# A change to a kernel

A Trainium2 kernel in raw Bass. Each change is traced through the code before it is run; then its result is given, and at the end why.

## The inputs

From the reference program:

~~~python
D_MODEL = 1024
BATCH = 1
SEQ = 512
DEPTH = 1
N_MIXERS = 2
EPS = 1e-6
DSW_PATTERNS = ((128, 1), (512, 4), (2048, 16))
DSW_GROUPS = len(DSW_PATTERNS)
DSW_HEADS = 16
DSW_HEAD_DIM = D_MODEL // DSW_HEADS
DSW_IN_DIM = 3 * DSW_GROUPS * DSW_HEADS * DSW_HEAD_DIM
GLA_HEADS = 4
GLA_DK = D_MODEL // 2
GLA_DV = D_MODEL
GLA_HK = GLA_DK // GLA_HEADS
GLA_HV = GLA_DV // GLA_HEADS
GLA_GATE_RANK = 16
GLA_TAU = 16.0
GLA_CHUNK = 64
GLA_SPLITS = (GLA_DK, 2 * GLA_DK, 2 * GLA_DK + GLA_DV, 2 * GLA_DK + GLA_DV + GLA_GATE_RANK)
GLA_IN_DIM = 2 * GLA_DK + 2 * GLA_DV + GLA_GATE_RANK
FFN_DIM = 2816
CONV_WIDTH = 3
N_ATTN_LAYERS = (DEPTH + 1) // N_MIXERS
N_GLA_LAYERS = DEPTH // N_MIXERS
kernel_name = "hybrid_dilated_attn_gla_convffn_adaln"
_drawn_inputs = setup_inputs
def setup_inputs(seed: int = 0) -> dict:
    key = jax.random.key(seed)
    ks = jax.random.split(key, 20)
    D, F = D_MODEL, FFN_DIM
    def nrm(k, shape, scale):
        return jax.random.normal(k, shape, jnp.float32) * scale
    return {
        "x": nrm(ks[0], (BATCH, SEQ, D), 1.0),
        "c": nrm(ks[1], (BATCH, D), 1.0),
        "w_ada": nrm(ks[2], (DEPTH, D, 6 * D), 0.5 * D ** -0.5),
        "b_ada": nrm(ks[3], (DEPTH, 6 * D), 0.01),
        "norm_mix": 1.0 + nrm(ks[4], (DEPTH, D), 0.01),
        "norm_ffn": 1.0 + nrm(ks[5], (DEPTH, D), 0.01),
        "attn_w_in": nrm(ks[6], (N_ATTN_LAYERS, D, DSW_IN_DIM), D ** -0.5),
        "attn_w_out": nrm(ks[7], (N_ATTN_LAYERS, D, D), D ** -0.5),
        "gla_w_in": nrm(ks[8], (N_GLA_LAYERS, D, GLA_IN_DIM), D ** -0.5),
        "gla_w_gate": nrm(ks[9], (N_GLA_LAYERS, GLA_GATE_RANK, GLA_DK), GLA_GATE_RANK ** -0.5),
        "gla_b_gate": nrm(ks[10], (N_GLA_LAYERS, GLA_DK), 0.01),
        "gla_norm": 1.0 + nrm(ks[11], (N_GLA_LAYERS, GLA_HV), 0.01),
        "gla_w_out": nrm(ks[12], (N_GLA_LAYERS, GLA_DV, D), GLA_DV ** -0.5),
        "ffn_w_up": nrm(ks[13], (DEPTH, D, 2 * F), D ** -0.5),
        "ffn_conv_w": nrm(ks[14], (DEPTH, CONV_WIDTH, F), CONV_WIDTH ** -0.5),
        "ffn_conv_b": nrm(ks[15], (DEPTH, F), 0.01),
        "ffn_w_down": nrm(ks[16], (DEPTH, F, D), F ** -0.5),
        "norm_final": 1.0 + nrm(ks[17], (D,), 0.01),
    }
def setup_inputs(seed=0):
    import zlib
    import numpy as np
    out = dict(_drawn_inputs(seed))
    spreads = {}
    factors = {'b_ada': 6.331, 'norm_mix': 8.0, 'norm_ffn': 8.0, 'ffn_conv_b': 8.0, 'norm_final': 5.746}
    for name, (base, spread) in spreads.items():
        noise = np.random.default_rng([zlib.crc32(name.encode()), seed]).standard_normal(out[name].shape)
        drawn = base * np.exp(spread * noise) if base else spread * noise
        out[name] = __import__('jax').numpy.asarray(drawn.astype(out[name].dtype))
    for name, factor in factors.items():
        out[name] = (out[name] * factor).astype(out[name].dtype)
    return out
~~~

## The kernel

This version passes the check below. Parts that the changes do not touch are left out, as marked.

~~~python
from contextlib import ExitStack
import concourse.bass as bass
from concourse import mybir
F32 = mybir.dt.float32
F32R = mybir.dt.float32r
ACT = mybir.ActivationFunctionType
ALU = mybir.AluOpType
AX = mybir.AxisListType
P = 128
T = 512
D = 1024
KT = D // P
NT = T // P
# ... lines 14 to 18 left out
HALF = T // 2
QUAD = 32
EPS = 1e-6
SCORE_SCALE = float(E) ** -0.5
MASKED = -3.0e38
ROOT_STEPS = 6
# ... lines 25 to 32 left out
MOD = 6 * KT
MIDDLE = (2, 6)
MOD1 = 2 * KT
ADA1 = ((0, 2), (2, 4), (4, 6), (6, 8))
# ... lines 37 to 49 left out
def decoder_layer(nc, x, c, w_ada, b_ada, norm_mix, norm_ffn, attn_w_in, attn_w_out,
# ... lines 51 to 60 left out
    with ctx:
        def tensor(scope, name, shape, dt=F32):
            return scope.enter_context(nc.sbuf_tensor(name, shape, dt))
        def sem(name):
            return ctx.enter_context(nc.semaphore(name))
        xT = tensor(ctx, "xT", [P, KT, T])
# ... lines 67 to 71 left out
        mask = tensor(ctx, "mask", [P, 2, HALF])
# ... lines 73 to 75 left out
        mod = tensor(ctx, "mod", [P, MOD])
        gain = tensor(ctx, "gain", [P, 2, KT])
# ... lines 78 to 91 left out
        probs = tensor(scope_a, "probs", [P, 2, 2, NT, HALF])
# ... lines 93 to 98 left out
        hh = tensor(scope_a, "hh", [P, KT, T], F32R)
        hl = tensor(scope_a, "hl", [P, KT, T], F32R)
        scope_a.close()
        scope_s = ExitStack()
        ada1 = tensor(scope_s, "ada1", [P, 2, KT, D // 2])
        acc1 = tensor(scope_s, "acc1", [P, MOD1 * P])
        x_nat = tensor(scope_s, "x_nat", [P, NT, D])
        xr_nat = tensor(scope_s, "xr_nat", [P, NT, D])
        xr = tensor(scope_s, "xr", [P, KT, T])
# ... lines 108 to 120 stand in the diff
        act_h = tensor(scope_f, "act_h", [P, FT, T], F32R)
        act_l = tensor(scope_f, "act_l", [P, FT, T], F32R)
        gate_in = tensor(scope_f, "gate_in", [P, T])
        gate = tensor(scope_f, "gate", [P, T])
        scope_f.close()
        scope_g = ExitStack()
        tensor(scope_g, "below_act_h", [P, (2 + 1 + 1 + 2 + 2 * KT) * T])
        wh_first = tensor(scope_g, "wh_first", [P, 2, KT, P], F32R)
        wl_first = tensor(scope_g, "wl_first", [P, 2, KT, P], F32R)
        scope_g.close()
        scope_e = ExitStack()
        out_n = tensor(scope_e, "out_n", [P, NT, D])
        nfin = tensor(scope_e, "nfin", [P, D])
        scope_e.close()
        banks = [ctx.enter_context(nc.psum_tensor(f"bank{i}", [P, T], F32)) for i in range(8)]
        proj, score, turn, o_acc = banks[0:2], banks[2:4], banks[4:6], banks[6:8]
# ... lines 137 to 143 stand in the diff
        cond_step, mod_step = sem("cond_step"), sem("mod_step")
        acc1_step, weighted, pool_acc1_step = sem("acc1_step"), sem("weighted"), sem("pool_acc1_step")
        start_turned = sem("start_turned")
        start_taken = sem("start_taken")
# ... lines 148 to 153 stand in the diff
        hh_done, hl_done = sem("hh_done"), sem("hl_done")
        mod1_done, mod1_taken = sem("mod1_done"), sem("mod1_taken")
        same_done = sem("same_done")
        h_ready, l_ready = sem("h_ready"), sem("l_ready")
        strip_done, strip_taken = sem("strip_done"), sem("strip_taken")
        tail_done = sem("tail_done")
        acc_step = sem("acc_step")
        y_done = sem("y_done")
        turned = [sem("turned0"), sem("turned1")]
        turn_taken = [sem("turn_taken0"), sem("turn_taken1")]
        scored, masked, nmax_done, exp_done = sem("scored"), sem("masked"), sem("nmax_done"), sem("exp_done")
        swapped, mix_dve, mix_act = sem("swapped"), sem("mix_dve"), sem("mix_act")
        scaled, pv_done = sem("scaled"), sem("pv_done")
        oa_copied, o_summed, oh_done, ol_done = sem("oa_copied"), sem("o_summed"), sem("oh_done"), sem("ol_done")
        x1_done = sem("x1_done")
        scores_seen, strip_seen = sem("scores_seen"), sem("strip_seen")
        fraw_in = [sem(f"fraw_in{i}") for i in range(FRAW)]
        fh_ready, fl_ready, fstrip_done = sem("fh_ready"), sem("fl_ready"), sem("fstrip_done")
        tap2_done, tap1_done, tap0_done = sem("tap2_done"), sem("tap1_done"), sem("tap0_done")
        gate_done, gated, act_h_done, act_l_done = sem("gate_done"), sem("gated"), sem("act_h_done"), sem("act_l_done")
        x2_done, nat_done, ssq_done, rstd_step, out_done, root_o_done, stored = (
            sem("x2_done"), sem("nat_done"), sem("ssq_done"), sem("rstd_step"), sem("out_done"),
            sem("root_o_done"), sem("stored"))
        gained, out_a_done = sem("gained"), sem("out_a_done")
# ... lines 178 to 192 left out
        out_banks = banks[0:OUT_AHEAD]
        fill_steps = [(o, t) for o in range(OUT_AHEAD) for t in range(KT - 1)]
        X1_STEPS = ([(o, slice(0, T)) for o in range(OUT_AHEAD)] +
                    [(o, slice(HALF * hf, HALF * (hf + 1))) for hf in range(2) for o in range(OUT_AHEAD, OUT_STRIPS)])
        def start_bank(c):
            return banks[(5, 6, 7, 4)[c]]
# ... lines 199 to 204 stand in the diff
            return isinstance(n, int) and n == 0
        def is_last(n):
            return isinstance(n, int) and n == PAIRS - 1
        def qkv_bank(n, par, s):
            return banks[2] if is_first(n) and s == 2 else proj[(par + s) % 2]
# ... lines 210 to 213 left out
                return None
            if is_first(n) and h < 8:
                return h // 2 + 3 if h < 6 else None
            return h // 2 + 2
# ... lines 218 to 224 stand in the diff
            return slice(at, at + n) if isinstance(at, int) else bass.ds(at, n)
        def bodies(eng, body):
            body(0, 0, True, False)
            with eng.Fori(0, (PAIRS - 2) // 2) as m:
# ... lines 229 to 232 left out
        def p_blocks(j):
            tiles = (2 * (j % 2), 2 * (j % 2) + 1)
            return [(b, part) for b in tiles for part in range(2) if not (j == 0 and b == 0 and part == 0)]
        def tile_of(t, f):
            at = slice(f, f + 1) if isinstance(f, int) else bass.ds(f, 1)
# ... lines 238 to 276 left out
        def _(sp):
            sp.dma_start(cond[:, 0, :], c_cols).then_inc(c_in, 16)
            for i in range(NT):
                sp.dma_start(x_nat[:, i, :], x_rows[i]).then_inc(x_in[i], 16)
            ada1_src = ada[:, :, 0:MOD1 * P].rearrange("p t (g n) -> p t g n", g=2)
            def load_ada1(c):
# ... lines 283 to 293 stand in the diff
            load_ada1(0)
            load_first(0)
            load_first(1)
            load_ada1(1)
# ... lines 298 to 300 left out
            def load_strips(n, first):
                for s in range(RING if first else 0, STRIPS):
                    kind, g = strip_of(s)
                    at = {"q": 0, "k": 1, "v": 2}[kind] * GROUPS * D + g * D
                    src = w_qkv[:, :, columns(sp, at + P * n, P)]
                    ada_loads = (4, 7) if first else (2, 5)
                    if s in ada_loads:
                        half = ada_loads.index(s)
                        src_ada = ada[:, half * KT // 2:(half + 1) * KT // 2, columns(sp, MOD1 * P + T * n, T)]
                    sp.wait_ge(h_ready, STRIPS * n + s - RING + 1)
                    sp.wait_ge(l_ready, STRIPS * n + s - RING + 1)
                    if at == 0:
                        sp.sem_inc(strip_seen, 1)
                    sp.dma_start(raw[:, s % RING], src).then_inc(raw_in[s % RING], 16)
                    if s in ada_loads:
# ... lines 316 to 322 stand in the diff
                load_strips(n, False)
            for o in range(OUT_STRIPS):
                g = QKV_STRIPS + o
                sp.wait_ge(h_ready, g - RING + 1)
                sp.wait_ge(l_ready, g - RING + 1)
                sp.dma_start(raw[:, g % RING], w_o[:, :, P * o:P * (o + 1)]).then_inc(raw_in[g % RING], 16)
            def up_columns(f, u):
                return w_up[:, :, columns(sp, FF * u + P * f, P)]
            for j in range(FRAW):
                sp.wait_ge(h_ready, QKV_STRIPS + OUT_STRIPS - 1 + j)
                sp.wait_ge(l_ready, QKV_STRIPS + OUT_STRIPS - 1 + j)
                sp.dma_start(raw[:, j], up_columns(0, j)).then_inc(fraw_in[j], 16)
            with sp.Fori(1, FT) as f:
                for u in range(2):
                    src = up_columns(f, u)
                    sp.wait_ge(fh_ready, 2 * f + u - FRAW + 1)
                    sp.wait_ge(fl_ready, 2 * f + u - FRAW + 1)
                    sp.dma_start(raw[:, u], src).then_inc(fraw_in[u], 16)
            with sp.Fori(0, FT // 2) as m:
                for u in range(2):
                    j = UP_STRIPS + 2 * m + u
                    src = w_down[columns(sp, 2 * m + u, 1)].rearrange("a p n -> p (a n)")
                    sp.wait_ge(fh_ready, j - FRAW + 1)
                    sp.wait_ge(fl_ready, j - FRAW + 1)
                    sp.dma_start(raw[:, u].rearrange("p t n -> p (t n)"), src).then_inc(fraw_in[u], 16)
            sp.wait_ge(act_l_done, FT)
            sp.wait_ge(fstrip_done, UP_STRIPS)
            sp.dma_start(nfin[:], norm_final.partition_broadcast(P)).then_inc(nfin_in, 16)
            for i in range(NT):
                for m, done in ((i, out_a_done), (i + NT, out_done)):
                    sp.wait_ge(done, i + 1)
                    sp.dma_start(out_rows[i][:, T * (m // 4):T * (m // 4 + 1)], out_part(out_n, m)).then_inc(stored, 16)
            sp.wait_ge(stored, 16 * 2 * NT)
        @block.gpsimd
        def _(pool):
            nc.gpsimd.memset(ident[:], 0.0).then_inc(const_done, 1)
            nc.gpsimd.memset(ones[:], 1.0).then_inc(const_done, 1)
            nc.gpsimd.memset(mask[:], 0.0).then_inc(const_done, 1)
            nc.gpsimd.memset(same[:], 0.0).then_inc(const_done, 1)
            pool.wait_ge(const_done, 4)
            nc.gpsimd.affine_select(out=ident[:], in_=ident[:], compare_op=ALU.not_equal, fill=1.0, base=0,
                                    pattern=[[-1, P]], channel_multiplier=1).then_inc(const_done, 1)
            view = same[:].rearrange("p (a i) -> p a i", i=4)
            nc.gpsimd.affine_select(out=view, in_=view, compare_op=ALU.not_equal, fill=1.0, base=0,
                                    pattern=[[0, P // 4], [-1, 4]], channel_multiplier=1).then_inc(const_done, 1)
            pool.wait_ge(const_done, 6)
            for r in range(4):
                if r:
                    pool.wait_ge(const_done, 6 + 2 * r)
                part = mask[QUAD * r:QUAD * (r + 1), 0]
                nc.gpsimd.affine_select(out=part[:, 0:P], in_=part[:, 0:P], compare_op=ALU.is_ge, fill=MASKED,
                                        base=-r, pattern=[[1, P]], channel_multiplier=-4).then_inc(const_done, 1)
                nc.gpsimd.affine_select(out=part[:, P:HALF], in_=part[:, P:HALF], compare_op=ALU.is_ge, fill=MASKED,
                                        base=r, pattern=[[-1, P]], channel_multiplier=4).then_inc(const_done, 1)
            pool.wait_ge(const_done, 14)
            for g in range(2):
                part = mask[:, 1, P * g:P * (g + 1)]
                nc.gpsimd.affine_select(out=part, in_=part, compare_op=ALU.is_ge, fill=MASKED,
                                        base=0, pattern=[[-1, P]], channel_multiplier=1).then_inc(const_done, 1)
            pool.wait_ge(norm_step, ROOT_STEPS)
            for i in (2, 3):
                nc.gpsimd.tensor_scalar(xr_nat[:, i], x_nat[:, i], root[:, ROOT_STEPS, i:i + 1], 0.0, ALU.mult, ALU.add
                                        ).then_inc(pool_xr_done, 1)
            part = acc1[:, 2 * P * ADA1[1][0]:2 * P * ADA1[1][1]]
            for t in range(1, KT):
                pool.wait_ge(weighted, t + 1)
                if t >= 2:
                    pool.wait_ge(pool_acc1_step, t - 1)
# ... lines 391 to 404 stand in the diff
            for i in range(NT):
                pe.wait_ge(x_in[i], 16)
            for t in range(KT):
                if t >= 4:
                    pe.wait_ge(start_taken, t - 3)
                for i in range(NT):
                    last = nc.tensor.transpose(banks[t % 4][:, P * i:P * (i + 1)], x_nat[:, i, P * t:P * (t + 1)], ident[:])
                last.then_inc(start_turned, 1)
            pe.wait_ge(rows_in, 5 * 16)
            nc.tensor.transpose(banks[4][:, 0:ROWS_A], rows_a[:], ident[0:ROWS_A, 0:ROWS_A])
            nc.tensor.transpose(banks[4][:, P:P + ROWS_B], rows_b[:], ident[0:ROWS_B, 0:ROWS_B]).then_inc(start_turned, 1)
            nc.tensor.matmul(banks[7][:, 0:P], same[:], same[:], start=True, stop=True).then_inc(same_done, 1)
            pe.wait_ge(xr_done, 2)
            pe.wait_ge(pool_xr_done, 2)
            for t in range(KT):
                pe.wait_ge(start_taken, KT + 2 + t - 3 if t >= 4 else KT - 3 + t)
                for i in range(NT):
                    last = nc.tensor.transpose(banks[t % 4][:, P * i:P * (i + 1)], xr_nat[:, i, P * t:P * (t + 1)], ident[:])
                last.then_inc(start_turned, 1)
            def start_modulation(c):
                lo, hi = ADA1[c]
                if c == 1:
                    pe.wait_ge(pool_acc1_step, KT - 1)
                else:
                    pe.wait_ge(acc1_step, KT * max(c, 1))
                for i in range(2 * (hi - lo)):
                    at = P * (2 * lo + i)
                    last = nc.tensor.transpose(start_bank(c)[:, P * i:P * (i + 1)], acc1[:, at:at + P],
                                               ident[:])
                last.then_inc(mod1_done, 1)
            def start_strips(tiles):
                for s, t in [(s, t) for t in tiles for s in range(RING)]:
# ... lines 437 to 443 stand in the diff
                    nc.tensor.matmul(bank[:], wl[:, s, t], hh[:, t], start=(t == 0), stop=False)
                    nc.tensor.matmul(bank[:], wh[:, s, t], hh[:, t], start=False, stop=False)
# ... lines 446 to 454 stand in the diff
                    nc.tensor.matmul(bank[:], wh[:, slot, t], xh[:, t], start=False, stop=False)
                    last = nc.tensor.matmul(bank[:], wh[:, slot, t], xl[:, t], start=False, stop=(t == KT - 1))
                return last
            def make_scores(n, par, d):
# ... lines 459 to 461 left out
                side, tiles = d // 2, (2 * (d % 2), 2 * (d % 2) + 1)
                for b in tiles:
                    at = HALF * (b % 2)
                    if side == 0:
                        lo = P * max(b - 1, 0)
                        for hd in range(2):
                            e = slice(E * hd, E * (hd + 1))
                            last = nc.tensor.matmul(score[hd][:, at + (P if b == 0 else 0):at + HALF],
                                                    q_t[e, par, 0, P * b:P * (b + 1)],
                                                    k_t[e, par, 0, lo:P * (b + 1)], start=True, stop=True)
                    else:
                        for g in (1, 2):
                            for hd in range(2):
                                e = slice(E * hd, E * (hd + 1))
# ... lines 476 to 529 left out
            def sum_squares(hf):
                pe.wait_ge(sq_added, OUT_STRIPS - 1 + (OUT_STRIPS - OUT_AHEAD) * hf)
# ... lines 532 to 535 left out
            def spread_root(hf):
                pe.wait_ge(diag_done, 2 * (hf + 1))
# ... lines 538 to 584 left out
            for hf in range(2):
                tokens = slice(HALF * hf, HALF * (hf + 1))
                for o in range(OUT_AHEAD, OUT_STRIPS):
                    if hf == 0:
                        pe.wait_ge(l_ready, QKV_STRIPS + o + 1)
                    pe.wait_ge(x1_done, o - OUT_AHEAD + 1 if hf == 0 else o + 1)
                    out_tiles(o, range(KT), tokens).then_inc(tail_done, 1)
                    if hf == 1 and o == OUT_AHEAD:
                        sum_squares(0)
                    if hf == 1 and o == OUT_STRIPS - 2:
                        spread_root(0)
            pe.wait_ge(fl_ready, 2)
            for hf in range(2):
                tokens = slice(HALF * hf, HALF * (hf + 1))
                for t in range(KT):
                    if hf == 0 and t == 3:
# ... lines 601 to 607 stand in the diff
                        last = nc.tensor.matmul(banks[j][:, tokens], wh_first[:, j, t], fl[:, t, tokens],
                                                start=False, stop=(t == KT - 1))
                        if hf == 1 and t == KT - 1:
                            last.then_inc(fstrip_done, 1)
            def up(i):
                for w in range(2):
                    for u in range(2):
# ... lines 615 to 621 left out
                        bank, slot = banks[2 * w + u], 2 * w + u
                        for t in range(KT):
                            nc.tensor.matmul(bank[:], wl[:, slot, t], fh[:, t], start=(t == 0), stop=False)
                            nc.tensor.matmul(bank[:], wh[:, slot, t], fh[:, t], start=False, stop=False)
                            last = nc.tensor.matmul(bank[:], wh[:, slot, t], fl[:, t], start=False, stop=(t == KT - 1))
# ... lines 627 to 666 left out
        def _(act):
# ... lines 668 to 673 left out
            nc.scalar.activation(cond[:, 1], cond[:, 0], ACT.Exp, scale=-1.0).then_inc(cond_step, 1)
# ... lines 675 to 678 left out
            act.wait_ge(const_done, 4)
# ... lines 680 to 684 left out
            for t in range(KT):
                act.wait_ge(start_turned, t + 1)
                nc.scalar.activation(xT[:, t], banks[t % 4][:], ACT.Copy).then_inc(start_taken, 1)
            act.wait_ge(start_turned, KT + 1)
            nc.scalar.activation(cols_a[:], banks[4][:, 0:ROWS_A], ACT.Copy).then_inc(start_taken, 1)
            nc.scalar.activation(cols_b[:], banks[4][:, P:P + ROWS_B], ACT.Copy).then_inc(start_taken, 1)
            for t in range(KT):
                act.wait_ge(start_turned, KT + 2 + t)
                nc.scalar.activation(xr[:, t], banks[t % 4][:], ACT.Copy).then_inc(start_taken, 1)
# ... lines 694 to 704 left out
            def weigh_ada1(t):
                act.wait_ge(ada1_in[4 + t // 2], 32)
                for k in (t, t + 1):
                    nc.scalar.activation(ada1_slice(1, k), ada1_slice(1, k), ACT.Copy, scale=cond[:, 4, k:k + 1]
                                         ).then_inc(weighted, 1)
            def start_high(c):
                act.wait_ge(mod_step, 2 * (c + 1))
                for t in range(*ADA1[c]):
# ... lines 713 to 728 stand in the diff
                act.wait_ge(turned[1], turns_before(n) + use + 1)
                nc.scalar.activation(dst, turn[1][:], ACT.Copy).then_inc(turn_taken[1], 1)
            def body(n, par, project, attend):
                before = 2 if project else 0
                for h in range(HALVES):
# ... lines 734 to 749 left out
                    if attend:
                        if h in SCORE_AT:
# ... lines 752 to 754 left out
                            for b in (2 * (d % 2), 2 * (d % 2) + 1):
                                for hd in range(2):
                                    tile = probs[:, hd, side, b, (P if d == 0 and b == 0 else 0):HALF]
                                    last = nc.scalar.activation(tile, tile, ACT.Exp, bias=nmax[:, side, b, hd:hd + 1],
                                                                scale=SCORE_SCALE, accum_out=stat[:, side, b, 1, hd:hd + 1])
                            last.then_inc(exp_done, 1)
                        if h == 8:
                            act.wait_ge(mix_dve, MIX_STEPS * (n - 1) + 3)
                            nc.scalar.activation(mix[:, 3:5], mix[:, 1:3], ACT.Exp, scale=SCORE_SCALE).then_inc(mix_act, 1)
# ... lines 764 to 778 left out
            def square(e):
                o, tokens = X1_STEPS[e]
                act.wait_ge(x1_done, e + 1)
                if e >= 3:
                    act.wait_ge(sq_added, e - 2)
                nc.scalar.activation(sq2[:, e % 2, tokens] if e else sq_sum[:], xT[:, o, tokens], ACT.Square
# ... lines 785 to 796 stand in the diff
            for e in range(4, 8):
                square(e)
                if e == 5:
                    split_first(split_h, 0, fh_ready, wh)
# ... lines 801 to 824 left out
            def up(i):
                for w in range(2):
                    f = 2 * i + w
                    for u in range(2):
# ... lines 829 to 832 left out
                        if u == 1:
                            act.wait_ge(fstrip_done, j)
                            nc.scalar.activation(gate_in[:], banks[2 * w][:], ACT.Identity, bias=tap(3, f),
                                                 scale=tap(2, f)).then_inc(tap2_done, 1)
# ... lines 837 to 854 left out
            for i in range(NT):
                act.wait_ge(gained, NT)
                act.wait_ge(rstd_step, 3 * (i // 2) + 3)
                nc.scalar.activation(out_part(out_n, i), out_part(out_n, i), ACT.Copy,
                                     scale=root[:, ROOT_STEPS, 2 * NT + i:2 * NT + i + 1]).then_inc(out_a_done, 1)
        @block.vector
        def _(dve):
            dve.wait_ge(cond_step, 1)
            nc.vector.tensor_scalar(cond[:, 2], cond[:, 1], 1.0, None, ALU.add).then_inc(cond_step, 1)
# ... lines 864 to 866 left out
            nc.vector.tensor_tensor(cond[:, 4], cond[:, 0], cond[:, 3], ALU.mult).then_inc(cond_step, 1)
            dve.wait_ge(cond_step, 4)
            def accumulate(c):
                lo, hi = ADA1[c]
# ... lines 871 to 877 stand in the diff
                    else:
                        dve.wait_ge(acc1_step, KT * max(c - 1, 0) + t)
                        nc.vector.scalar_tensor_tensor(part, ada1_slice(c, t), cond[:, 4, t:t + 1], part,
                                                       ALU.mult, ALU.add).then_inc(acc1_step, 1)
            def add_square(e):
                tokens = X1_STEPS[e][1]
# ... lines 884 to 886 left out
                nc.vector.tensor_tensor(sq_sum[:, tokens], sq_sum[:, tokens], sq2[:, e % 2, tokens], ALU.add
                                        ).then_inc(sq_added, 1)
            def inverse_root(q, sums, lo, hi):
                v, y, r = root[:, 1, lo:hi], root[:, 3, lo:hi], root[:, ROOT_STEPS, lo:hi]
                nc.vector.tensor_scalar(v, sums, 1.0 / D, EPS, ALU.mult, ALU.add).then_inc(norm_step, 1)
# ... lines 892 to 894 left out
                nc.vector.tensor_tensor(root[:, 4, lo:hi], y, y, ALU.mult).then_inc(norm_step, 1)
                dve.wait_ge(norm_step, ROOT_STEPS * q + 3)
                nc.vector.tensor_tensor(root[:, 5, lo:hi], root[:, 4, lo:hi], v, ALU.mult).then_inc(norm_step, 1)
                dve.wait_ge(norm_step, ROOT_STEPS * q + 4)
                nc.vector.tensor_scalar(root[:, 0, lo:hi], root[:, 5, lo:hi], -0.5, 1.5, ALU.mult, ALU.add
                                        ).then_inc(norm_step, 1)
                dve.wait_ge(norm_step, ROOT_STEPS * q + 5)
                nc.vector.tensor_tensor(r, y, root[:, 0, lo:hi], ALU.mult).then_inc(norm_step, 1)
                dve.wait_ge(norm_step, ROOT_STEPS * (q + 1))
            dve.wait_ge(row_squares, NT)
            inverse_root(0, root[:, 0, 0:NT], 0, NT)
# ... lines 906 to 918 stand in the diff
            def split_qkv(n, s):
                split_l(h_ready, STRIPS * n + s + 1, raw[:, s % RING], wh[:, qkv_slot(n, s)],
                        wl[:, qkv_slot(n, s)], l_ready)
            dve.sem_inc(masked, 1)
            dve.sem_inc(o_summed, 1)
            def start_gains(c):
                lo, hi = ADA1[c]
                dve.wait_ge(mod1_done, c + 1)
                nc.vector.tensor_reduce(of_tiles(mod_raw, lo, hi),
                                        start_bank(c)[:].rearrange("p (g t n) -> p g t n", g=2, n=P), AX.X, ALU.add
# ... lines 929 to 931 left out
                nc.vector.tensor_tensor(of_tiles(mod, lo, hi), of_tiles(mod_raw, lo, hi), of_tiles(cols_a, lo, hi), ALU.add
                                        ).then_inc(mod_step, 1)
                dve.wait_ge(mod_step, 2 * c + 1)
                nc.vector.scalar_tensor_tensor(gain[:, 0, lo:hi], mod[:, KT + lo:KT + hi], 1.0,
                                               cols_a[:, MOD + lo:MOD + hi], ALU.add, ALU.mult).then_inc(mod_step, 1)
                dve.wait_ge(mod_step, 2 * (c + 1))
            def start_tiles(c):
# ... lines 939 to 948 stand in the diff
            accumulate(0)
            split_qkv(0, 0)
# ... lines 951 to 956 stand in the diff
            start_gains(2)
            accumulate(3)
            start_gains(3)
            start_tiles(3)
            def take_turn(n, use, dst):
                dve.wait_ge(turned[0], turns_before(n) + use + 1)
                nc.vector.tensor_copy(dst, turn[0][:]).then_inc(turn_taken[0], 1)
            def mask_scores(n, d):
# ... lines 965 to 967 left out
                for b in (2 * (d % 2), 2 * (d % 2) + 1):
                    lo = P if d == 0 and b == 0 else 0
                    for hd in range(2):
                        last = nc.vector.tensor_tensor_reduce(
                            probs[:, hd, side, b, lo:HALF], score[hd][:, HALF * (b % 2) + lo:HALF * (b % 2 + 1)],
                            mask[:, side, lo:HALF], 1.0, MASKED, ALU.add, ALU.max, stat[:, side, b, 0, hd:hd + 1])
# ... lines 974 to 976 left out
                nc.vector.tensor_scalar(nmax[:, side, b:b + 2], stat[:, side, b:b + 2, 0], -SCORE_SCALE, None,
                                        ALU.mult).then_inc(nmax_done, 1)
            def weigh(units):
                for u in units:
                    hd, j = u % 2, u // 2
                    side = j // 2
                    for b in (2 * (j % 2), 2 * (j % 2) + 1):
                        tile = probs[:, hd, side, b, (P if j == 0 and b == 0 else 0):HALF]
                        last = nc.vector.tensor_scalar(tile, tile, mix[:, 5, side, b, hd:hd + 1], None, ALU.mult)
                    last.then_inc(scaled, 1)
            def body(n, par, project, attend):
                before = 2 if project else 0
                for h in range(HALVES):
# ... lines 990 to 1014 left out
                    if attend:
                        if h in SCORE_AT:
                            mask_scores(n, SCORE_AT[h])
                        if h == 8:
# ... lines 1019 to 1028 left out
                            nc.vector.tensor_tensor(mix[:, 1], stat[:, :, :, 0], mix[:, 0], ALU.subtract).then_inc(mix_dve, 1)
                            nc.vector.tensor_tensor(mix[:, 2], swap[:, ::-1, :, 0], mix[:, 0],
                                                    ALU.subtract).then_inc(mix_dve, 1)
                        if h == 9:
                            dve.wait_ge(mix_act, n)
                            nc.vector.tensor_tensor(mix[:, 5], stat[:, :, :, 1], mix[:, 3], ALU.mult).then_inc(mix_dve, 1)
                            nc.vector.tensor_tensor(mix[:, 6], swap[:, ::-1, :, 1], mix[:, 4], ALU.mult).then_inc(mix_dve, 1)
                            dve.wait_ge(mix_dve, MIX_STEPS * (n - 1) + 5)
                            nc.vector.tensor_tensor(mix[:, 7], mix[:, 5], mix[:, 6], ALU.add).then_inc(mix_dve, 1)
# ... lines 1038 to 1040 left out
                            nc.vector.tensor_tensor(mix[:, 5], mix[:, 3], mix[:, 8], ALU.mult).then_inc(mix_dve, 1)
# ... lines 1042 to 1052 left out
                if attend:
                    dve.wait_ge(oa_copied, n)
                    nat = "p (b j r) -> p b j r"
                    nc.vector.tensor_tensor(o_sum[:].rearrange(nat, b=NT, r=4), o_a[:].rearrange(nat, b=NT, r=4),
                                            o_acc[1][:].rearrange("p (r b j) -> p b j r", b=NT, r=4),
                                            ALU.add).then_inc(o_summed, 1)
                    dve.wait_ge(oh_done, n)
                    at = bass.ds(n - 1, 1)
                    nc.vector.tensor_tensor(ol[:, at].rearrange("p a n -> p (a n)"), o_sum[:],
                                            oh[:, at].rearrange("p a n -> p (a n)").bitcast(F32),
                                            ALU.subtract).then_inc(ol_done, 1)
            bodies(dve, body)
            dve.wait_ge(turn_taken[1], turns_before(PAIRS - 1) + 2)
            nc.vector.tensor_tensor(mod[:, MOD1:MOD], mod_raw[:, MOD1:MOD], cols_a[:, MOD1:MOD], ALU.add
                                    ).then_inc(mod_step, 1)
            dve.wait_ge(mod_step, 2 * len(ADA1) + 1)
            nc.vector.scalar_tensor_tensor(gain[:, 1], mod[:, 4 * KT:5 * KT], 1.0, cols_a[:, MOD + KT:MOD + 2 * KT],
                                           ALU.add, ALU.mult).then_inc(mod_step, 1)
            dve.wait_ge(mod_step, 2 * len(ADA1) + 2)
            def add_attention(e):
                o, tokens = X1_STEPS[e]
# ... lines 1074 to 1077 left out
                nc.vector.scalar_tensor_tensor(xT[:, o, tokens], out_banks[o % 4][:, tokens],
                                               mod[:, 2 * KT + o:2 * KT + o + 1], xT[:, o, tokens],
                                               ALU.mult, ALU.add).then_inc(x1_done, 1)
                if e not in (0, 1, 8):
                    add_square(e - 1)
            def second_root(hf):
                lo = NT + 2 * hf
                dve.wait_ge(sq_summed, hf + 1)
                inverse_root(1 + hf, squares[:, 2 * hf:2 * hf + 2], lo, lo + 2)
                for i in (2 * hf, 2 * hf + 1):
                    nc.vector.tensor_scalar(diag[:, P * i:P * (i + 1)], ident[:], root[:, ROOT_STEPS, NT + i:NT + i + 1],
                                            None, ALU.mult).then_inc(diag_done, 1)
            def second_norm(hf, t):
# ... lines 1091 to 1100 stand in the diff
            for e in range(4, 8):
                add_attention(e)
                if e == 5:
                    split_first(split_l, 0, fl_ready, wl)
            add_square(7)
# ... lines 1106 to 1123 left out
            def gate_branch(f, w):
                dve.wait_ge(gate_done, f + 1)
                dve.wait_ge(fstrip_done, 2 * f + 2)
                nc.vector.tensor_tensor(gate[:], gate[:], banks[2 * w + 1][:], ALU.mult).then_inc(gated, 1)
                dve.wait_ge(act_h_done, f + 1)
                nc.vector.tensor_tensor(tile_of(act_l, f), gate[:], tile_of(act_h, f).bitcast(F32),
                                        ALU.subtract).then_inc(act_l_done, 1)
            def up(i):
                for w in range(2):
                    f = 2 * i + w
                    for u in range(2):
# ... lines 1135 to 1137 left out
                        if u == 1:
                            for back, done, before in ((1, tap1_done, tap2_done), (2, tap0_done, tap1_done)):
                                dve.wait_ge(before, f + 1)
                                nc.vector.scalar_tensor_tensor(gate_in[:, back:T], banks[2 * w][:, 0:T - back],
                                                               tap(2 - back, f), gate_in[:, back:T],
                                                               ALU.mult, ALU.add).then_inc(done, 1)
# ... lines 1144 to 1151 left out
            def add_ffn(o, tokens=slice(0, T)):
                dve.wait_ge(y_done, o + 1)
                nc.vector.scalar_tensor_tensor(xT[:, o, tokens], y_bank(o)[:, tokens], mod[:, 5 * KT + o:5 * KT + o + 1],
                                               xT[:, o, tokens], ALU.mult, ALU.add).then_inc(x2_done, 1)
            def last_root(pair):
# ... lines 1157 to 1159 left out
                nc.vector.tensor_tensor(root[:, 0, lo:lo + 2], ssq_o[:, at, 0], ssq_o[:, at, 1], ALU.add).then_inc(rstd_step, 1)
# ... lines 1161 to 1209 left out
~~~

## The check

Each version is built for the chip and then run in the instruction-level simulator with its race detector on. The run must end, and the outputs must be finite and agree with the reference within bounds. A version can fail by a data race, a semaphore race, a deadlock, NaN or inf, wrong values, a read of memory that it has not written, or a refusal by the build. The simulator fills memory that was never written with NaN and refuses most reads of bytes that still belong to an earlier tile.

## Change 1, to the kernel above

~~~diff
--- before.py
+++ after.py
@@ -108,13 +108,14 @@
         rows_a = tensor(scope_s, "rows_a", [ROWS_A, P])
         rows_b = tensor(scope_s, "rows_b", [ROWS_B, P])
         xn = tensor(scope_s, "xn", [P, 2, T])
+        other = tensor(scope_s, "other", [P, P])
         same = tensor(scope_s, "same", [4, P])
         scope_s.close()
         scope_f = ExitStack()
         sq2 = tensor(scope_f, "sq2", [P, 2, T])
         sq_sum = tensor(scope_f, "sq_sum", [P, T])
         diag = tensor(scope_f, "diag", [P, T])
-        xn2 = tensor(scope_f, "xn2", [P, 2, HALF])
+        xn2 = tensor(scope_f, "xn2", [P, 4, HALF])
         xs2 = tensor(scope_f, "xs2", [P, 2, HALF])
         fh = tensor(scope_f, "fh", [P, KT, T], F32R)
         fl = tensor(scope_f, "fl", [P, KT, T], F32R)
@@ -137,7 +138,7 @@
         squares = banks[5]
         x_in = [sem(f"x_in{i}") for i in range(NT)]
         c_in, rows_in, nfin_in = sem("c_in"), sem("rows_in"), sem("nfin_in")
-        ada1_in = [sem(f"ada1_in{i}") for i in range(KT)]
+        ada1_in = [sem(f"ada1_in{i}") for i in range(len(ADA1) * KT // 2)]
         raw_in = [sem(f"raw_in{i}") for i in range(RING)]
         ada_in = sem("ada_in")
         const_done = sem("const_done")
@@ -148,6 +149,8 @@
         sq_done, sq_summed, sq_added = sem("sq_done"), sem("sq_summed"), sem("sq_added")
         row_squares = sem("row_squares")
         norm_step, root_done = sem("norm_step"), sem("root_done")
+        low_done = [sem("low_done0"), sem("low_done1")]
+        middle_xn, middle_low = sem("middle_xn"), sem("middle_low")
         pool_xr_done, shifted = sem("pool_xr_done"), sem("shifted")
         xr_done, diag_done, spread_done = sem("xr_done"), sem("diag_done"), sem("spread_done")
         xn_done = sem("xn_done")
@@ -199,6 +202,12 @@
         BACK_AT = {4: (0,), 5: (1,), 6: (2, 3), 7: (4, 5, 6, 7)}
         def out_part(t, m):
             return t[:, m % 4, T * (m // 4):T * (m // 4 + 1)]
+        def outer_before(t):
+            return t if t < MIDDLE[1] else t - (MIDDLE[1] - MIDDLE[0])
+        def low_of(t):
+            if MIDDLE[0] <= t < MIDDLE[1]:
+                return middle_low, t - MIDDLE[0] + 1
+            return hl_done, outer_before(t) + 1
         def y_bank(o):
             return banks[(o + 4) % 8]
         def is_first(n):
@@ -218,7 +227,9 @@
         def out_slot(o):
             return {2: 3, 3: 2}.get(o, o % FRING)
         def ada1_slice(c, t):
-            return ada1[:, c % 2, t]
+            if c < 2:
+                return ada1[:, c, t]
+            return (x_nat, xr_nat)[c - 2][:, t // 2, D // 2 * (t % 2):D // 2 * (t % 2 + 1)]
         def of_tiles(t, lo, hi):
             return t[:, 0:MOD1].rearrange("p (g t) -> p g t", g=2)[:, :, lo:hi]
         def columns(eng, at, n):
@@ -283,11 +294,13 @@
                 lo, hi = ADA1[c]
                 for t in range(KT):
                     if c == 2:
-                        sp.wait_ge(acc1_step, t + 1)
+                        sp.wait_ge(xr_done, 2)
+                        sp.wait_ge(pool_xr_done, 2)
+                        sp.wait_ge(start_turned, KT)
                     if c == 3:
-                        sp.wait_ge(pool_acc1_step, max(t, 1))
+                        sp.wait_ge(start_turned, 2 * KT + 1)
                     sp.dma_start(ada1_slice(c, t).rearrange("p (g n) -> p g n", g=2), ada1_src[:, t, :, P * lo:P * hi]
-                                 ).then_inc(ada1_in[4 * (c % 2) + t // 2], 16)
+                                 ).then_inc(ada1_in[4 * c + t // 2], 16)
             def load_first(s):
                 sp.dma_start(raw[:, s], w_qkv[:, :, 2 * GROUPS * D + s * D:2 * GROUPS * D + s * D + P]
                              ).then_inc(raw_in[s], 16)
@@ -316,7 +329,7 @@
                         if not (first and half == 0):
                             sp.wait_ge(acc_step, KT * n + 4 * half)
                         elif first:
-                            sp.wait_ge(hl_done, KT)
+                            sp.wait_ge(*low_of(KT - 1))
                         sp.dma_start(ada_raw[:], src_ada).then_inc(ada_in, 16)
             load_strips(0, True)
             with sp.Fori(1, PAIRS) as n:
@@ -391,14 +404,15 @@
                 nc.gpsimd.tensor_tensor(part, ada1_slice(1, 0) if t == 1 else part, ada1_slice(1, t), ALU.add
                                         ).then_inc(pool_acc1_step, 1)
             for t in range(*MIDDLE):
-                pool.wait_ge(xn_done, t + 1)
-                nc.gpsimd.tensor_tensor(hl[:, t], xn[:, t % 2], hh[:, t].bitcast(F32), ALU.subtract).then_inc(hl_done, 1)
+                pool.wait_ge(middle_xn, t - MIDDLE[0] + 1)
+                nc.gpsimd.tensor_tensor(hl[:, t], xn[:, t % 2], hh[:, t].bitcast(F32), ALU.subtract
+                                        ).then_inc(middle_low, 1)
             for hf in range(2):
-                for t in range(KT):
-                    pool.wait_ge(shifted, KT * hf + t + 1)
-                    nc.gpsimd.tensor_tensor(fl[:, t, HALF * hf:HALF * (hf + 1)], xs2[:, t % 2],
-                                            fh[:, t, HALF * hf:HALF * (hf + 1)].bitcast(F32), ALU.subtract
-                                            ).then_inc(hl_done, 1)
+                for t in range(0, KT, 2):
+                    tokens = slice(HALF * hf, HALF * (hf + 1))
+                    pool.wait_ge(shifted, (KT * hf + t) // 2 + 1)
+                    nc.gpsimd.tensor_tensor(fl[:, t, tokens], xs2[:, t // 2 % 2], fh[:, t, tokens].bitcast(F32),
+                                            ALU.subtract).then_inc(low_done[0], 1)
         @block.tensor
         def _(pe):
             pe.wait_ge(const_done, 16)
@@ -437,7 +451,7 @@
                     if t == 0:
                         pe.wait_ge(l_ready, s + 1)
                     if s == 0:
-                        pe.wait_ge(hl_done, t + 1)
+                        pe.wait_ge(*low_of(t))
                     bank = qkv_bank(0, 0, s)
                     if t == 0:
                         pe.wait_ge(start_taken, 2 * KT + 2)
@@ -446,9 +460,13 @@
                     last = nc.tensor.matmul(bank[:], wh[:, s, t], hl[:, t], start=False, stop=(t == KT - 1))
                     if t == KT - 1:
                         last.then_inc(strip_done, 1)
-            for c, tiles in enumerate(ADA1):
-                start_modulation(c)
-                start_strips(range(*tiles))
+            start_modulation(0)
+            start_strips((0, 1))
+            start_modulation(1)
+            start_modulation(2)
+            start_strips((2, 3))
+            start_modulation(3)
+            start_strips((4, 5, 6, 7))
             def half_strip(bank, slot, half, xh, xl):
                 for t in range(half * KT // 2, (half + 1) * KT // 2):
                     nc.tensor.matmul(bank[:], wl[:, slot, t], xh[:, t], start=(t == 0), stop=False)
@@ -601,7 +619,7 @@
                         sum_squares(1)
                     if hf == 0 and t == 6:
                         spread_root(1)
-                    pe.wait_ge(hl_done, KT * (hf + 1) + t + 1)
+                    pe.wait_ge(low_done[t % 2], (KT * hf + t) // 2 + 1)
                     for j in range(2):
                         nc.tensor.matmul(banks[j][:, tokens], wl_first[:, j, t], fh[:, t, tokens], start=(t == 0), stop=False)
                         nc.tensor.matmul(banks[j][:, tokens], wh_first[:, j, t], fh[:, t, tokens], start=False, stop=False)
@@ -713,16 +731,17 @@
                     nc.scalar.activation(hh[:, t], xr[:, t], ACT.Identity, bias=mod[:, t:t + 1],
                                          scale=gain[:, 0, t:t + 1]).then_inc(hh_done, 1)
                     if t in range(*MIDDLE):
-                        act.wait_ge(hl_done, t - 1)
+                        act.wait_ge(*low_of(t - 2))
                         nc.scalar.activation(xn[:, t % 2], xr[:, t], ACT.Identity, bias=mod[:, t:t + 1],
-                                             scale=gain[:, 0, t:t + 1]).then_inc(xn_done, 1)
+                                             scale=gain[:, 0, t:t + 1]).then_inc(middle_xn, 1)
             split_qkv(0, 0)
             split_qkv(0, 1)
             weigh_ada1(0)
+            weigh_ada1(2)
             start_high(0)
-            for t in (2, 4, 6):
-                weigh_ada1(t)
             split_qkv(0, 2)
+            weigh_ada1(4)
+            weigh_ada1(6)
             for c in (1, 2, 3):
                 start_high(c)
             def take_turn(n, use, dst):
@@ -785,12 +804,14 @@
                                      ).then_inc(sq_done, 1)
             def high_part(hf, t):
                 tokens = slice(HALF * hf, HALF * (hf + 1))
-                act.wait_ge(xn_done, KT * (hf + 1) + t + 1)
+                n = KT * hf + t
+                act.wait_ge(xn_done, outer_before(KT) + n + 1)
                 shift = mod[:, 3 * KT + t:3 * KT + t + 1]
-                nc.scalar.activation(fh[:, t, tokens], xn2[:, t % 2], ACT.Identity, bias=shift).then_inc(hh_done, 1)
-                if KT * hf + t >= 2:
-                    act.wait_ge(hl_done, KT * (hf + 1) + t - 1)
-                nc.scalar.activation(xs2[:, t % 2], xn2[:, t % 2], ACT.Identity, bias=shift).then_inc(shifted, 1)
+                nc.scalar.activation(fh[:, t, tokens], xn2[:, t % 4], ACT.Identity, bias=shift).then_inc(hh_done, 1)
+                if t % 2 == 0:
+                    if n >= 4:
+                        act.wait_ge(low_done[0], (n - 4) // 2 + 1)
+                    nc.scalar.activation(xs2[:, t // 2 % 2], xn2[:, t % 4], ACT.Identity, bias=shift).then_inc(shifted, 1)
             for o in range(OUT_AHEAD):
                 split_out(split_h, OUT_AHEAD + o, h_ready, wh)
                 square(o)
@@ -871,7 +892,7 @@
                 part = acc1[:, 2 * P * lo:2 * P * hi]
                 for t in range(KT):
                     if t % 2 == 0:
-                        dve.wait_ge(ada1_in[4 * (c % 2) + t // 2], 32 * (1 + c // 2))
+                        dve.wait_ge(ada1_in[4 * c + t // 2], 32)
                     if t == 0:
                         nc.vector.tensor_scalar(part, ada1_slice(c, 0), cond[:, 4, 0:1], None, ALU.mult
                                                 ).then_inc(acc1_step, 1)
@@ -906,13 +927,6 @@
             for i in range(2):
                 nc.vector.tensor_scalar(xr_nat[:, i], x_nat[:, i], root[:, ROOT_STEPS, i:i + 1], None, ALU.mult
                                         ).then_inc(xr_done, 1)
-            dve.wait_ge(same_done, 1)
-            dve.wait_ge(const_done, 16)
-            nc.vector.tensor_scalar(xn[:, 0, 0:P], banks[7][:, 0:P], 1.0, -MASKED, ALU.subtract, ALU.mult
-                                    ).then_inc(same_done, 1)
-            dve.wait_ge(same_done, 2)
-            nc.vector.tensor_tensor(mask[:, 1, P:HALF], mask[:, 1, P:HALF], xn[:, 0, 0:P], ALU.min).then_inc(same_done, 1)
-            dve.wait_ge(same_done, 3)
             def split_l(ready, value, src, high, dst, done):
                 dve.wait_ge(ready, value)
                 nc.vector.tensor_tensor(dst, src, high.bitcast(F32), ALU.subtract).then_inc(done, 1)
@@ -939,10 +953,10 @@
                 for t in range(*ADA1[c]):
                     dve.wait_ge(start_taken, KT + 2 + t + 1)
                     if t >= 2:
-                        dve.wait_ge(hl_done, t - 1)
+                        dve.wait_ge(*low_of(t - 2))
                     nc.vector.tensor_scalar(xn[:, t % 2], xr[:, t], gain[:, 0, t:t + 1], mod[:, t:t + 1],
                                             ALU.mult, ALU.add).then_inc(xn_done, 1)
-                    dve.wait_ge(xn_done, t + 1)
+                    dve.wait_ge(xn_done, outer_before(t) + 1)
                     dve.wait_ge(hh_done, t + 1)
                     nc.vector.tensor_tensor(hl[:, t], xn[:, t % 2], hh[:, t].bitcast(F32), ALU.subtract
                                             ).then_inc(hl_done, 1)
@@ -951,6 +965,12 @@
             start_gains(0)
             split_qkv(0, 1)
             start_tiles(0)
+            dve.wait_ge(same_done, 1)
+            dve.wait_ge(const_done, 16)
+            nc.vector.tensor_scalar(other[:], banks[7][:, 0:P], 1.0, -MASKED, ALU.subtract, ALU.mult).then_inc(same_done, 1)
+            dve.wait_ge(same_done, 2)
+            nc.vector.tensor_tensor(mask[:, 1, P:HALF], mask[:, 1, P:HALF], other[:], ALU.min).then_inc(same_done, 1)
+            dve.wait_ge(same_done, 3)
             split_qkv(0, 2)
             accumulate(2)
             start_gains(1)
@@ -1091,10 +1111,17 @@
                 tokens = slice(HALF * hf, HALF * (hf + 1))
                 if t == 0:
                     dve.wait_ge(spread_done, hf + 1)
-                if KT * hf + t >= 2:
-                    dve.wait_ge(shifted, KT * hf + t - 1)
-                nc.vector.scalar_tensor_tensor(xn2[:, t % 2], xT[:, t, tokens], gain[:, 1, t:t + 1],
+                n = KT * hf + t
+                if n >= 4:
+                    dve.wait_ge(low_done[1] if t % 2 else shifted, (n - 4) // 2 + 1)
+                nc.vector.scalar_tensor_tensor(xn2[:, t % 4], xT[:, t, tokens], gain[:, 1, t:t + 1],
                                                o_acc[hf][:, 0:HALF], ALU.mult, ALU.mult).then_inc(xn_done, 1)
+                if t in (2, 4, 6, 7):
+                    odd = t - 1 if t < 7 else 7
+                    dve.wait_ge(hh_done, KT * (hf + 1) + odd + 1)
+                    nc.vector.scalar_tensor_tensor(fl[:, odd, tokens], xn2[:, odd % 4], mod[:, 3 * KT + odd:3 * KT + odd + 1],
+                                                   fh[:, odd, tokens].bitcast(F32), ALU.add, ALU.subtract
+                                                   ).then_inc(low_done[1], 1)
             for o in range(OUT_AHEAD):
                 add_attention(o)
                 split_out(split_l, OUT_AHEAD + o, l_ready, wl)
~~~

### Trace

**Step 1. The hunks.**
- Hunk 1 adds `other` ([P,P], 512 B) before `same`, and grows `xn2` from [P,2,HALF] to [P,4,HALF].
- Hunk 2 enlarges `ada1_in` to 4*8//2 = 16 semaphores.
- Hunk 3 adds `low_done[0..1]`, `middle_xn` and `middle_low`.
- Hunk 4 adds `outer_before` and `low_of`.
- Hunk 5 puts `ada1_slice` chunks 2 and 3 in `x_nat` and `xr_nat`.
- Hunk 6 changes the waits in `load_ada1`.
- Hunk 7 changes the `ada_raw` wait.
- Hunk 8 has Pool use `middle_*` and write only even `fl` tiles, with `low_done[0]`.
- Hunks 9 to 11 change PE waits and the order of `start_modulation` and `start_strips`.
- Hunks 12 and 13 change ACT order, `middle_xn`, and `xs2` for even tiles only.
- Hunks 14 to 17 change DVE: the `ada1_in` wait, the moved `same` block, `start_tiles`, and `second_norm`, which now writes odd `fl` tiles.

**Step 2. Chunk loads into `x_nat` and `xr_nat`.** Could a load overwrite rows still being read? For c = 2 the SP waits `xr_done` 2, `pool_xr_done` 2 and `start_turned` 8. These cover the DVE and Pool readers and PE's eight rounds of transposes of `x_nat`. The row-square readers come before `inverse_root` through `row_squares`. For c = 3 the wait is `start_turned` 2*8+1 = 17. The increments are 8, then 1 for the rows, then 8, so 17 is the last transpose of `xr_nat`. The shape is [:, t//2, 512*(t%2) : +512], with t//2 at most 3. Each semaphore 4*c + t//2 takes two 16s, and the DVE waits 32. This closes.

**Step 3. `hl` and `xn` counts.** `hl_done` now rises only by DVE tiles 0, 1, 6 and 7. `low_of(0)` gives 1, `low_of(1)` gives 2, `low_of(6)` gives 3 and `low_of(7)` gives 4. The middle tiles give `middle_low` 1 to 4. For xn slots, ACT tile 2 waits `hl_done` 1, and tile 4 waits `middle_low` 1. DVE tile 6 waits `middle_low` 3, and tile 7 waits 4. `xn_done` is 1, 2, 3, 4, matching `outer_before(t)+1`. The SP's `low_of(7)` is `hl_done` 4. Does that drop Pool's tiles? DVE tile 7 itself waited `middle_low` 4, so they are ordered through it.

**Step 4. The moved `same` block and bank 7.** `start_bank(2)` is bank 7, which `other` reads. PE modulation 2 waits `acc1_step` 16, which accumulate(2) completes after `dve.wait_ge(same_done, 3)`. The read of bank 7 is therefore finished first.

Could the new order hang? PE runs modulation 0, strips 0-1, modulation 1, modulation 2, strips 2-3. DVE runs gains(0), tiles(0), the same block, split 2, accumulate(2), gains(1). Modulation 1 needs Pool's 7 steps, fed by `weighted`, which ACT finishes after `split_qkv(0, 2)`. Strips 0-1 need `l_ready` for strip 2, which DVE gives after that ACT split. Modulation 2 needs accumulate(2), which does not need gains(1). There is no cycle in the printed lines.

**Step 5. Second norm, by hand.** n = 0..3 fill slots 0..3 with no wait. At t = 2 the DVE also writes `fl` tile 1, at 4 tile 3, at 6 tile 5 and at 7 tile 7. n = 4 waits `shifted` 1 (tile 0). n = 5 waits `low_done[1]` 1 (tile 1), posted at t = 2. n = 7 waits 2. In half 1, n = 8 waits `shifted` 3 (tile 4) and n = 9 waits `low_done[1]` 3 (tile 5). Each odd write waits `hh_done` 8*(hf+1)+odd+1, so `fh` is present. For xs2, n = 4 waits `low_done[0]` 1. PE waits `low_done[t%2]` (8*hf+t)//2+1, so tile 7 of half 0 needs 4. The counts hold. The operands of the new `scalar_tensor_tensor` are all SBUF from partition 0, with a [P,1] scalar.

**Step 6. The growth of `xn2`.** Which addresses move? Scope F in words per partition, with T = 512:
- before: `sq2` 2T, `sq_sum` T, `diag` T, `xn2` 2*256 = T, `xs2` T, `fh` 8T, `fl` 8T, a sum of 22T, so `act_h` starts at 22T.
- after: `xn2` is 4*256 = 2T, so `fh` starts at 7T, `fl` at 15T and `act_h` at 23T. Tile 7 of `fl` is [22T, 23T).

Scope G opens after scope F closes, from the same base, and its filler must name that same total: `tensor(scope_g, "below_act_h", [P, (2 + 1 + 1 + 2 + 2 * KT) * T])`. This is 22T, and the diff does not touch it. The "2" there was `xn2` plus `xs2`, now 3T. `wh_first` therefore still starts at 22T and spans 2*8*128 = 2048 words, [22T, 26T). Its first T words, u = 0 and t = 0..3, lie exactly on `fl[:, 7, 0:512]`.

**Step 7. Do those accesses meet in time?** PE reads `wh_first[:, j, t]` in the loop over hf and t, for j = 0, 1. DVE writes `fl[:, odd, tokens]` with odd = 7 at t = 7 of each half. For hf = 0 that writes words 22T to 22T+255, which are `wh_first[:, 0, 0]` and `wh_first[:, 0, 1]`.

Is the write ordered after PE's half-0 reads of those weights? The waits DVE meets up to that write are `spread_done` 1, `shifted`, `low_done[1]` and `hh_done` 16. `spread_done` 1 comes from `spread_root(0)`, before PE's up loop. The other waits chain to ACT, Pool and DVE itself, and Pool's `low_done[0]` is not gated by a PE read of the weights. Inside the loop PE's reads at t = 0 and 1 wait only `low_done[0]` 1 and `low_done[1]` 1. PE's wait for `low_done[1]` 4 at t = 7 makes PE follow DVE, never DVE follow PE. The pair is unordered: PE reads and DVE writes the same SBUF bytes.

**Step 8. What follows on data.** PE's half-1 matmuls at t = 0 and 1 read `wh_first[:, 0, 0..1]` after the half-0 write has replaced them with low parts of tile 7. The numbers would be wrong even without the race. The half-1 write of `fl[:, 7, 256:512]` lands on `wh_first[:, 0, 2..3]`, again with reads in PE's half 1 not ordered against it. The body of `split_first`, which writes the weights, is left out. The read and write above are both printed and do not depend on it.

**Step 9. Remaining space.** Scope S gains 512 B and scope F 2 KiB. Neither peak can be formed, because the context tensors are partly left out.

**Step 10. Weighing.** The semaphore work closes in the printed lines. The unedited filler leaves `wh_first` over the last tile of `fl`. The first fault expected is the unordered overlap of the DVE write and the PE reads of step 7, which the race detector should report before any comparison of outputs. Wrong values would be the second symptom. The forecast is a data race in SBUF.

Verdict before the run: it fails with a data race (chance of passing: 4 in 100).

### Result

The version read memory that it had not written, or went out of bounds.

~~~text
RuntimeError: Attempt to read data for sbuf tensor wh_first (id: 62) accessed memory that's potentially conflicting with
  - fl (line 63, 
~~~

## Trying a fix

Steps 6 and 7 found it: the filler stops at 22T although `act_h` now starts at 23T, so `wh_first` (tensor id 62) shares bytes with `fl`'s last tile. Line 63 is the `return` in the helper `tensor`. The message is cut after it.

~~~diff
--- before.py
+++ after.py
@@ -126,5 +126,5 @@
         scope_f.close()
         scope_g = ExitStack()
-        tensor(scope_g, "below_act_h", [P, (2 + 1 + 1 + 2 + 2 * KT) * T])
+        tensor(scope_g, "below_act_h", [P, (2 + 1 + 1 + 3 + 2 * KT) * T])
         wh_first = tensor(scope_g, "wh_first", [P, 2, KT, P], F32R)
         wl_first = tensor(scope_g, "wl_first", [P, 2, KT, P], F32R)
~~~

`xn2` takes 2T and `xs2` takes T, so the filler becomes 23T and `wh_first` begins where `fl` ends. The two weight tensors then span 23T to 31T, inside `act_h`'s 22T. The new risk is the last T, which may touch older data placed by left-out lines. The slot counts of step 5 hold, but the half-1 interleaving of `second_norm` is partly unprinted. A pass is likely. Chance of passing: 85 in 100.

The patched version passed the check.

The patched version passes, so the refused read is gone, and the counts of steps 2 to 5 held in that run, though no run tested those hunks alone; it was not run on a chip. The patch cures the fault: `wh_first` moves to 23T, where `act_h` starts, with no added wait and no part of the change given up. The last T that the forecast feared, 30T to 31T, raised no complaint. The printed lines show no other filler to mend.

## Why change 1 failed

The rule is the check's: most reads of bytes that still belong to another tile are refused. DVE posts `low_done[1]` 4 after its write at t = 7 of the first half, and PE waits for it at t = 7 of that half. PE's second-half read of `wh_first[:, 0, 0]` therefore certainly comes after the write. Which read was refused is not shown, and a first-half read may have been caught earlier.

Before the change the filler's 22T equalled the sum of the tensors below `act_h`, so the first weights lay only on `act_h` and `fl` ended where they began. By the code a chip would be harmed too: PE would multiply by low parts of tile 7 in place of weights.

The trace in hindsight. Steps 6 to 8 found the overlap and their arithmetic recounts correctly; step 10 ranked its symptoms wrongly. It says the overlap is one "which the race detector should report before any comparison of outputs". It weighed a race against wrong values only, and never against the check's stated refusal of "most reads of bytes that still belong to an earlier tile".

The printed code shows the order that step 7 itself noted: `pe.wait_ge(low_done[t % 2], (KT * hf + t) // 2 + 1)` makes PE follow the DVE write at t = 7. What can be unordered is the first-half reads of t = 0 and 1 against the first write and, as step 8 adds, the second-half reads of t = 2 and 3 against the second write. An ordered read of another tensor's bytes is in most cases the check's refused read, not a data race.

Step 7 was also too sure that the first pair is unordered: the lines that call `second_root` and `second_norm` are left out, and `second_root(1)` waits `sq_summed` 2, while PE runs `sum_squares(1)` only at t == 3 of its first half. If DVE runs `second_root(1)` before the t = 7 write, and `sum_squares(1)` posts that count, the write follows the first-half reads of t = 0 and 1.

Step 1 miscounts the hunks: the diff has 18, and the DVE changes are hunks 14 to 18, with `second_norm` in the last. The verdict does not rest on that count.

The race claimed in step 7 and the wrong values of step 8 both go away in the patched version, since they need the same overlap.

To carry over. When a tensor in a scope grows, recount every hand-written filler that sizes a second scope over the same space. If an overlap is found, ask whether a read certainly follows the foreign write, because this check refuses most such reads itself.
